# A change to a kernel

A Trainium2 kernel in Tile. Each change is traced through the code before it is run; then its result is given, and at the end why.

## The inputs

From the reference program:

~~~python
D_MODEL = 1024
BATCH = 1
SEQ = 512
DEPTH = 1
GRID_W = 64
CTX_LEN = 256
M_HEADS = 8
M_QK_DIM = 64
M_V_DIM = 128
M_QK = M_HEADS * M_QK_DIM
M_V = M_HEADS * M_V_DIM
M_CHUNK = 64
H_HEADS = 8
H_K_DIM = 128
H_V_DIM = 128
H_K = H_HEADS * H_K_DIM
H_V = H_HEADS * H_V_DIM
H_CHUNK = 16
FFN_HIDDEN = 2816
N_MOD = 9
EPS = 1e-6
PROJ_SIZES = (M_QK, M_QK, M_V, M_V, 2 * M_HEADS, 2 * M_HEADS,
              H_K, 2 * H_K, H_V, H_V, D_MODEL, D_MODEL)
ATTN_HEADS = 8
KV_HEADS = 2
HEAD_DIM = 64
Q_PER_KV = ATTN_HEADS // KV_HEADS
ATTN_WIDTH = ATTN_HEADS * HEAD_DIM
KV_WIDTH = KV_HEADS * HEAD_DIM
SSM_WIDTH = D_MODEL - ATTN_WIDTH
SSM_GROUP = 16
SSM_GROUPS = SSM_WIDTH // SSM_GROUP
SSM_STATE = 64
CMP_BLOCK = 32
CMP_STRIDE = 16
CMP_HIDDEN = 256
SEL_BLOCK = 64
SEL_TOPN = 16
WINDOW = 512
Q_BLOCK = 128
FORCE_SCORE = 1.0e4
ROPE_THETA = 10000.0
FFN_DIM = 2816
CONV_WIDTH = 3
NORM_EPS = 1e-6
IN_WIDTH = ATTN_WIDTH + 6 * KV_WIDTH + 3 * ATTN_HEADS + SSM_WIDTH
def setup_inputs(seed=0):
    out = dict(first_inputs(seed))
    for name, value in second_inputs(seed + 1).items():
        if name != "x":
            out[name + "_2"] = value
    return out
def setup_inputs(seed=0):
    import zlib
    import numpy as np
    out = dict(_drawn_inputs(seed))
    spreads = {}
    factors = {'lam_re_2': 200.0,
     'lam_im_2': 32.24,
     'log_step_2': 38.008,
     'b_re_2': 36.68,
     'b_im_2': 38.072,
     'c_re_2': 37.624,
     'c_im_2': 37.152}
    for name, (base, spread) in spreads.items():
        noise = np.random.default_rng([zlib.crc32(name.encode()), seed]).standard_normal(out[name].shape)
        drawn = base * np.exp(spread * noise) if base else spread * noise
        out[name] = jnp.asarray(drawn.astype(out[name].dtype))
    for name, factor in factors.items():
        out[name] = (out[name] * factor).astype(out[name].dtype)
    return out
~~~

## The kernel

This version passes the check below. Parts that the changes do not touch are left out, as marked.

~~~python
from contextlib import ExitStack, contextmanager
import numpy as np
import concourse.bass as bass
import concourse.tile as tile
from concourse import mybir
from concourse.masks import make_identity
F32 = mybir.dt.float32
F32R = mybir.dt.float32r
BF16 = mybir.dt.bfloat16
I32 = mybir.dt.int32
U8 = mybir.dt.uint8
AF = mybir.ActivationFunctionType
# ... lines 13 to 22 left out
def _vec_items(i):
    yield "cv", np.concatenate([_cols(i["c"]), _cols(i["c_ctx"]), _cols(i["c_2"])], 1)
    yield "ada_b", _cols(i["ada_b"])
    yield "ada_b2", _cols(i["b_ada_2"])
    b = i["mix_b_in"][0]
    yield "b_mix", _cols(np.concatenate([b[0:1024], b[2048:3072], b[3104:6176], b[7200:10272]]))
    z = np.zeros(24, np.float32)
    yield "b_if", _cols(np.concatenate([b[3072:3080], z, b[3080:3088], z, b[3088:3096], z, b[3096:3104], z]))
    yield "lbl", np.concatenate([_cols(i["hgrn_lb_logits"][d, j]) for j in (0, 1) for d in (0, 1)], 1)
    yield "g_mn", _cols(i["mlstm_norm"])
    yield "g_hn", _cols(i["hgrn_norm"])
    cw = i["conv_w_2"][0]
    yield "cw", np.concatenate([_cols(cw[t]) for t in range(3)], 1)
    yield "cb", _cols(i["conv_b_2"])
    yield "g_attn", _cols(i["attn_norm_g_2"])
    yield "g_ssm", _cols(i["ssm_norm_g_2"])
    yield "b_glu", _cols(i["b_glu_2"])
    yield "pe_k", _cols(i["pe_k_2"])
    yield "pe_v", _cols(i["pe_v_2"])
    yield "lam_re", _cols(i["lam_re_2"])
    yield "lam_im", _cols(i["lam_im_2"])
    yield "lstep", np.repeat(i["log_step_2"].reshape(16, 2), 64, axis=1).T
    yield "g_ffn1", _cols(i["ffn1_norm"])
    yield "g_mix", _cols(i["mix_norm"])
    yield "g_ffn2", _cols(i["ffn2_norm"])
    yield "g_final", _cols(i["final_norm"])
    yield "g_n1", _cols(i["norm1_g_2"])
    yield "g_n2", _cols(i["norm2_g_2"])
    yield "g_nf", _cols(i["normf_g_2"])
def _layout(i):
# ... lines 53 to 57 left out
    out["vec"] = np.concatenate([a for _, a in items], 1)
# ... lines 59 to 76 left out
    out["ada_r"] = rows(i["ada_w"][0][:, 2 * D :])
    out["ada_r2"] = rows(i["w_ada_2"][0])
# ... lines 79 to 125 left out
class Net:
    bg = None
    kinds = {}
    def __init__(self, tc, ins, offs):
        self.tc, self.nc, self.ins, self.offs = tc, tc.nc, ins, offs
        self.uid = 0
        self.bgs = ExitStack()
    def nm(self, p):
        self.uid += 1
        return f"{p}_{self.uid}"
# ... lines 136 to 138 left out
    def pool(self, **k):
        if k.get("space") != bass.MemoryType.DRAM:
            k["reuse_waits"] = "tile"
        return self.tc.tile_pool(**k)
    def setup(self, es):
        nc, tc = self.nc, self.tc
        self.cp = cp = es.enter_context(self.pool(name="const", bufs=1))
        self.wp = es.enter_context(self.pool(name="wts", bufs=3))
        self.xp = es.enter_context(self.pool(name="xres", bufs=1))
        self.hp = es.enter_context(self.pool(name="hp", bufs=8))
        self.pp = es.enter_context(self.pool(name="psum", bufs=1, space=PSUM))
        self.dp = es.enter_context(self.pool(name="spill", bufs=1, space=bass.MemoryType.DRAM))
        self.vec = cp.tile(list(self.ins["vec"].shape), F32, name="vec")
        nc.sync.dma_start(self.vec, self.ins["vec"])
# ... lines 153 to 162 left out
        self.mod2 = cp.tile([128, 6, KT], F32, name="mod2")
# ... lines 164 to 170 left out
    def split_w(self, raw, shape, pool=None):
# ... lines 172 to 176 left out
        nc.vector.tensor_tensor(lo, raw, hi.bitcast(F32), ALU.subtract)
# ... lines 178 to 220 left out
    def ada_product(self, w, outs, bias, chunk, b, tag):
# ... lines 222 to 225 left out
        row = self.adp.tile([2, 256], F32, tag="arow", name=self.nm("arow"), bufs=1)
# ... lines 227 to 233 left out
    def c_rows(self, ids):
        nc = self.nc
        t = self.adp.tile([128, len(ids), D], F32, tag="crow", name=self.nm("crow"), bufs=1)
        for i, ci in enumerate(ids):
            nc.sync.dma_start(t[:, i], self.ins["c_rows"][ci].partition_broadcast(128))
        nc.scalar.activation(t, t, AF.Silu)
        return t
    def ada_steps(self, src, bias, ids, jobs, done=None):
        nc = self.nc
        cr = self.c_rows(ids)
        todo = [(c, b0 + b, b, outs) for c, b0, outs in jobs for b in range(4)]
        def load(i):
            if i < len(todo):
                w = self.adp.tile([128, 2, D], F32, tag="araw", name=self.nm("araw"), bufs=2)
                nc.sync.dma_start(w, src[todo[i][1]])
                return w
        w = load(0)
        for i, (c, _, b, outs) in enumerate(todo):
            nxt = load(i + 1)
            for n, o in enumerate(outs):
                for h in range(2):
                    k = 2 * b + h
# ... lines 256 to 262 stand in the diff
                if done:
                    done(c)
            w = nxt
    @contextmanager
    def rank(self, n):
# ... lines 268 to 276 stand in the diff
        self.bg = None
        self.bgs.close()
    def ssq(self, width, pool=None, tag="tok"):
        acc, rs = [(pool or self.hp).tile([128, T], F32, tag=tag, name=self.nm(n)) for n in ("ssum", "rs")]
        return dict(acc=acc, rs=rs, width=width)
    def ssq_add(self, st, src, sl, k, eng=None, scale=1.0):
        nc = self.nc
        acc = st["acc"][:, sl]
        with self.rank(-100):
# ... lines 286 to 316 left out
    def new_xm(self, es):
        self.xmt = self.xm_tiles(T, "xm", es.enter_context(self.pool(name="xmx", bufs=1, side="right")))
# ... lines 319 to 323 left out
    def norm_tile(self, xm, x, rs, a, sh, k, sl, pool=False):
# ... lines 325 to 328 left out
        if pool:
# ... lines 330 to 332 left out
            nc.vector.tensor_tensor(lo, t, hi.bitcast(F32), ALU.subtract)
        else:
            nc.vector.scalar_tensor_tensor(t, x, ak, rs[:, sl], ALU.mult, ALU.mult)
            nc.scalar.activation(hi, t, AF.Identity, bias=sk)
            nc.vector.scalar_tensor_tensor(lo, t, sk, hi.bitcast(F32), ALU.add, ALU.subtract)
# ... lines 338 to 344 left out
    HALVES = (slice(0, TC), slice(TC, T))
    def ffn(self, segs, w_in, w_out, act=None, group0=None, tail=None, nlast=2):
        nc = self.nc
        NG = 11
        def act_in(j, ps, hs):
            for si, (xm, wd, _, _) in enumerate(segs):
                if act is not None:
                    sa = act(ps[si][0], ps[si][1], j)
                else:
                    sa = self.tp.tile([128, T], F32, tag="sq", name=self.nm("sa"), bufs=4)[:, :wd]
                    nc.scalar.activation(sa, ps[si][0], AF.Silu)
                    nc.vector.tensor_tensor(sa, sa, ps[si][1], ALU.mult)
# ... lines 357 to 371 stand in the diff
                ps = self.in_psum(segs)
                if j == 0:
                    for si, (xm, wd, _, _) in enumerate(segs):
                        for sl in self.HALVES[: wd // TC]:
                            for k in range(KT):
                                xh, xl = [a[:, sl] for a in xm[k]]
                                for ai in range(2):
                                    p, (wh, wl) = ps[si][ai][:, sl], ws[ai][k]
                                    nc.tensor.matmul(p, wh, xh, start=k == 0, stop=False)
                                    nc.tensor.matmul(p, wl, xh, start=False, stop=False)
                            for k in range(KT):
                                for ai in range(2):
                                    nc.tensor.matmul(ps[si][ai][:, sl], ws[ai][k][0], xm[k][1][:, sl], start=False,
                                                     stop=k == KT - 1)
                else:
                    for ai in range(2):
# ... lines 388 to 395 stand in the diff
            w = lambda n: [(wh[:, n * 128 : n * 128 + 128], wl[:, n * 128 : n * 128 + 128]) for wh, wl in ww]
            for n2 in range(0, KT, 2):
                for si, (_, wd, res, gt) in enumerate(segs):
                    po = None
                    for n in (n2, n2 + 1):
                        if wd == T or n == n2:
                            po = self.bank("o", [128, 2, 256] if wd < T else [128, 512])
# ... lines 403 to 415 stand in the diff
                for si in reversed(range(len(segs))):
                    _, wd, res, gt = segs[si]
                    for sl in self.HALVES[: wd // TC]:
                        xs = [(a[:, sl], b[:, sl]) for a, b in hs[si]]
                        for n in range(KT):
                            p = self.bank("au"[n % 2])[:, :TC]
                            c = slice(n * 128, n * 128 + 128)
                            self.mm3(p, [(a[:, c], b[:, c]) for a, b in ww], xs)
                            r = res[n][:, sl]
                            nc.vector.scalar_tensor_tensor(r, p, gt[:, n : n + 1], r, ALU.mult, ALU.add)
                            tail(si, n, sl)
        hs = []
        for gi in range(NG):
# ... lines 429 to 437 stand in the diff
    def in_psum(self, segs):
        ps = []
        for seg in segs:
            if seg[1] == T:
                ps.append([self.bank(tg) for tg in "au"])
            else:
                pc = self.bank("c", [128, 2, 256])
                ps.append([pc[:, 0], pc[:, 1], pc.rearrange("p a t -> p (a t)")])
        return ps
    def block1_ffn1(self):
        nc, tc = self.nc, self.tc
        with ExitStack() as es:
            pool = lambda **k: es.enter_context(self.pool(**k))
            self.kinds = dict(u="a", c="p", o="t")
            self.tp = pool(name="tmp", bufs=2, side="right")
            segs = [(self.xm, T, None, None), (self.cm, TC, None, None)]
            with self.pool(name="start", bufs=4) as sp, self.pool(name="adas", bufs=2, side="right") as self.adp:
                group0 = self.ffn1_start(self.xmt, self.cmt, segs, sp)
            self.adp = self.bgs.enter_context(self.pool(name="ada", bufs=2, side="right"))
            self.gate_bounds()
            self.hhp = pool(name="hid", bufs=6)
            hx = self.cp.tile([128, 2, KT], F32, name="hgate1")
            mx, mc = self.modx, self.modc
            def done(c):
                if c == 2:
# ... lines 463 to 469 stand in the diff
                    st[si] = self.ssq(D)
                self.ssq_add(st[si], (self.xk, self.hr)[si][n][:, sl], sl, n, nc.vector if sl.start else nc.gpsimd)
                if n == KT - 1:
                    ps = self.bank("o")
                    self.ssq_rstd(st[si], sl, ps)
            self.ffn([(segs[0][0], T, self.xk, hx[:, 0]), (segs[1][0], TC, self.hr, hx[:, 1])],
                     self.ins["ffn1_in"], self.ins["ffn1_out"], group0=group0, tail=tail, nlast=3)
            g = self.v("g_mix")
            self.norm_mod(self.cmt, self.hr, st[1]["rs"], self.coef(g, mc[:, 4]), mc[:, 3], self.HALVES[:1])
            self.norm_mod(self.xmt, self.xk, st[0]["rs"], self.coef(g, mx[:, 4]), mx[:, 3], self.HALVES)
    def ffn1_start(self, xm, cm, segs, sp):
        nc = self.nc
        aw, g = self.ins["ada_w"], self.v("g_ffn1")
        self.xk = [self.xr[:, k] for k in range(KT)]
        araw, wraw = {}, {}
        def ld(b):
            for c in (1, 0):
                p = (self.adp, 2) if b == 0 else (sp, 5)
                araw[c, b] = p[0].tile([128, KT, 256], F32, tag="araw", name=self.nm("araw"), bufs=p[1])
                nc.sync.dma_start(araw[c, b], aw[c * 4 + b])
        def ldw(b):
            wraw[b] = self.load_w(self.ins["ffn1_in"][0:4][:, :, 2 * b : 2 * b + 2].rearrange("j p k m -> p j k m"), [4, 2, 128])
        for k in range(0, KT, 4):
            nc.sync.dma_start(self.xr[:, k : k + 4], self.ins["x"][k : k + 4].rearrange("k p t -> p k t"))
# ... lines 494 to 502 left out
        for k in range(0, KT, 2):
            nc.sync.dma_start(hr[k // 2], self.ins["ctx"][k : k + 2].rearrange("k p t -> p k t"))
# ... lines 505 to 511 left out
        full, half = slice(0, T), slice(0, TC)
# ... lines 513 to 517 left out
        ps = [self.in_psum(segs) for _ in range(2)]
# ... lines 519 to 536 left out
        def ctx(b):
            for c in [c for c in (1, 0) if (c, b) in cacc]:
                self.ada_finish([cacc[c, b]], [self.modc[:, c]], "ada_b", c, b, "o")
            s2 = slice(2 * b, 2 * b + 2)
# ... lines 541 to 544 left out
        for b in range(4):
            rest = [c for c in (1, 0) if (c, b) not in on_pe]
            for c in (1, 0):
                if c not in rest:
                    self.ada_product(araw[c, b], [self.modx[:, c], self.modc[:, c]], "ada_b", c, b, "o")
            accs = [self.ada_dot(araw[c, b], 0) for c in rest]
            for c, acc in zip(rest, accs):
                self.ada_finish([acc], [self.modx[:, c]], "ada_b", c, b, "o")
            ws[b] = self.split_w(wraw[b], [4, 2, 128])
            s2 = slice(2 * b, 2 * b + 2)
# ... lines 555 to 557 left out
            for c in rest:
                cacc[c, b] = self.ada_dot2(araw[c, b], 1, self.adp)
# ... lines 560 to 573 left out
    def mix_consts_in(self, tp):
# ... lines 575 to 591 left out
        nc.vector.tensor_tensor(self.m8, e16, e8, ALU.subtract)
# ... lines 593 to 595 left out
        nc.vector.tensor_tensor(self.mU, e8, self.mL, ALU.subtract)
# ... lines 597 to 602 left out
    def gate_bounds(self):
# ... lines 604 to 608 left out
        for j in range(2):
            nc.vector.tensor_tensor(e[:, j], l[:, j], m, ALU.subtract)
# ... lines 611 to 624 left out
    def mix_w(self, j):
        h, l = self.weights(self.ins["mix_fm"][j], [KT, 128])
        return [(h[:, k], l[:, k]) for k in range(KT)]
    def proj(self, w, seg, halves=False, tag="p"):
# ... lines 629 to 631 left out
        for sl in self.HALVES if halves else (slice(0, wd),):
            self.mm3(ps[:, sl], w, [[a[:, sl] for a in x] for x in xs], int(halves))
        return ps
    def vproj(self, src, bias, pool, tag, ones_col, nbs=range(4), bufs=6):
        nc = self.nc
        wd = 130 if ones_col else 128
        v = [pool.tile([128, 2 * len(nbs), wd], F32, tag=tag, name=self.nm("v"), bufs=bufs) for _ in range(6)]
# ... lines 639 to 655 left out
        for ni, nb in enumerate(nbs):
            bt = self.tp.tile([128, 256], F32, tag="vb", name=self.nm("vb"))
            nc.sync.dma_start(bt, self.ins["mix_vb"][bias, nb * 256 : nb * 256 + 256].partition_broadcast(128))
# ... lines 659 to 674 left out
    def hgrn_dir(self, h, d, q):
# ... lines 676 to 692 left out
        G = w.tile([128, 64, 9], F32, tag="w9", bufs=1, name=self.nm("G"))
# ... lines 694 to 717 left out
        lo, hi = slice(0, 4), slice(4, 8)
# ... lines 719 to 758 left out
    def hgrn_head(self, h, v):
# ... lines 760 to 771 left out
        X, Z, Y1, Y2 = [self.bank("a") for _ in range(4)]
        flat = [[D2[d][i].rearrange("p b e -> p (b e)") for i in range(2)] for d in range(2)]
        for Y, (qf, kf) in ((Y1, flat[0]), (Y2, flat[1])):
            for c in range(4):
                cs = slice(c * 128, c * 128 + 128)
                mm(Y[:, cs], kf[:, cs], qf[:, cs], start=True, stop=True)
        (Qf, Kf, pf, sf, _, _), (Qb, Kb, pb, sb, _, _) = D2
        for lv, dst, hb in ((3, X, 128), (2, X, 64), (1, X, 32), (0, Z, 128)):
# ... lines 780 to 791 left out
            for c in range(4):
                for b in range(128 // hb):
                    bs = slice(c * 128 + b * hb, c * 128 + b * hb + hb)
# ... lines 795 to 836 left out
        po = self.bank("o", [128, 4, 128])
        for c in range(4):
            cs = slice(c * 128, c * 128 + 128)
            mm(po[:, c], at[:, cs], v[c][:, h], start=True, stop=False)
            mm(po[:, c], QE[0][:, cs], S[0][:, c], start=False, stop=False)
            mm(po[:, c], QE[1][:, cs], S[1][:, 3 - c], start=False, stop=True)
        o = self.hp.tile([128, 4, 128], F32, tag="tok", name=self.nm("hh"))
        for c in range(4):
            nc.scalar.activation(o[:, c], po[:, c], AF.Square, accum_out=self.ssh[:, c, h : h + 1])
        nc.scalar.activation(o, po, AF.Copy)
        return o
    def block1_hgrn(self):
        tc, nc = self.tc, self.nc
        with self.pool(name="vh", bufs=1) as vp:
            with self.pool(name="xperm", bufs=16) as self.wk:
                v = self.vproj(self.ins["mix_hv"], 1, vp, "hv", False)
            with self.pool(name="wk", bufs=2) as self.wk:
                self.hh = [self.hgrn_head(h, v) for h in range(8)]
    def mlstm_rows(self, rp):
# ... lines 856 to 860 left out
        I_, Fg = row("gi"), row("gf")
# ... lines 862 to 871 left out
        nc.vector.scalar_tensor_tensor(Fg, Fg, 0.0, e, ALU.min, ALU.subtract)
# ... lines 873 to 879 left out
        nc.vector.tensor_tensor(a, I_, b, ALU.subtract)
# ... lines 881 to 888 left out
        for c in range(4):
            cs = slice(c * 128, c * 128 + 128)
            nc.vector.tensor_tensor_scan(M[:, cs], a[:, cs], a[:, cs], m_[:, c : c + 1], ALU.max, ALU.max)
            l = slice(c * 128 + 127, c * 128 + 128)
# ... lines 893 to 897 left out
        nc.vector.tensor_tensor(dec, m_[:, 0:4], ML, ALU.subtract)
        nc.scalar.activation(dec, dec, AF.Exp)
        wi, ws = [self.hp.tile([128, T], F32, tag="tok", name=self.nm("wis"))[:NR] for _ in range(2)]
        fl = Fg[:, :T]
        for c in range(4):
            cs = slice(c * 128, c * 128 + 128)
# ... lines 904 to 930 left out
        for d in range(2):
# ... lines 932 to 934 left out
            nc.vector.tensor_tensor(self.MS[64 + 32 * d : 72 + 32 * d], src, hi.bitcast(F32), ALU.subtract)
# ... lines 936 to 974 left out
    def mlstm_half(self, hf):
# ... lines 976 to 992 left out
        v = self.vproj(self.ins["mix_mv"], 0, w, "mv", True, (2 * hf, 2 * hf + 1))
# ... lines 994 to 1001 left out
        for d in range(2):
            order = (0, 1, 2) if d == 0 else (3, 2, 1)
            hs = slice(hf * 4, hf * 4 + 4)
# ... lines 1005 to 1011 left out
            for p in range(2):
                p0 = self.bank("t", [128, 130])
                p1 = self.bank("o", [128, 3, 130])
                for hh in range(2):
                    h4 = p * 2 + hh
                    rs = slice(hh * 64, hh * 64 + 64)
# ... lines 1018 to 1027 left out
        for h4 in range(4):
            h = hf * 4 + h4
            p, bs = h4 // 2, slice(h4 % 2 * 64, h4 % 2 * 64 + 64)
            P = self.bank("P")
            for c in range(4):
                cs = slice(c * 128, c * 128 + 128)
                mm(P[:, cs], k[p][bs, cs], q[p][bs, cs], start=True, stop=True)
            H = w.tile([128, 4, 2, 130], F32, tag="H", name=self.nm("H"))
            for d in range(2):
# ... lines 1037 to 1040 left out
                for c in range(4):
                    cs = slice(c * 128, c * 128 + 128)
                    nc.scalar.activation(A[:, cs], B[:, cs], AF.Exp, bias=self.TS[:, d, c, 0, h : h + 1], scale=-1.0)
                nc.vector.tensor_tensor(A, A, P, ALU.mult)
                for c in range(4):
                    cs = slice(c * 128, c * 128 + 128)
                    po = self.bank("tp"[c % 2], [128, 2, 130])
                    mm(po[:, 1], q[p][bs, cs], C[p, d][bs, c if d == 0 else 3 - c], start=True, stop=True)
                    mm(po[:, 0], A[:, cs], v[c][:, h4], start=True, stop=True)
                    nc.scalar.activation(H[:, c, d], po[:, 1], AF.Copy, scale=self.TS[:, d, c, 1, h : h + 1])
                    nc.vector.tensor_tensor(H[:, c, d], H[:, c, d], po[:, 0], ALU.add)
# ... lines 1052 to 1063 left out
    def block1_mlstm(self):
        tc, nc = self.tc, self.nc
        with self.pool(name="wkm", bufs=2, side="right") as self.wk:
# ... lines 1067 to 1071 left out
    def split(self, pool, tag, src, bufs):
        hl = [pool.tile([128, T], F32R, tag=tag, name=self.nm("sp"), bufs=bufs) for _ in range(2)]
        self.split_into(hl, src)
        return hl
    def split_into(self, hl, src):
        self.nc.scalar.activation(hl[0], src, AF.Copy)
        self.nc.vector.tensor_tensor(hl[1], src, hl[0].bitcast(F32), ALU.subtract)
    def mix_heads(self, w):
        nc = self.nc
        bm = self.v("b_mix")
        hm, hh = [], []
        for kind, tok, j, gain, out, ss in ((1, self.hh, self.HG, "g_hn", hh, self.ssh), (0, self.hm, self.MO, "g_mn", hm, self.ssm)):
# ... lines 1084 to 1106 left out
        return hm, hh
    def block1_merge(self, xd):
        nc, tc = self.nc, self.tc
        bm = self.v("b_mix")
        with self.pool(name="wkf", bufs=2) as w, self.pool(name="ht", bufs=32) as self.ht:
            hm, hh = self.mix_heads(w)
            mg = []
            for n in range(KT):
                parts = []
                for j, pw, hv in ((self.GM, "proj_m", hm), (self.GH, "proj_h", hh)):
# ... lines 1117 to 1119 left out
                    h_, l_ = self.weights(self.ins[pw][n], [KT, 128])
# ... lines 1121 to 1131 left out
    def out_proj(self, name, xs, gate, a, sh, ks=range(KT)):
# ... lines 1133 to 1135 left out
        for sl in self.HALVES:
            for i, n in enumerate((6, 7, 0, 1, 2, 3, 4, 5) if sl.start else range(KT)):
                h, l = held.pop(n) if n in held else self.weights(self.ins[name][n], [KT, 128])
# ... lines 1139 to 1147 left out
    def block1_mix(self):
        nc, tc = self.nc, self.tc
        with self.pool(name="mc", bufs=1) as self.mc, self.pool(name="tmpm", bufs=2) as self.tp:
# ... lines 1151 to 1154 left out
            with self.pool(name="mp", bufs=1, side="right") as self.mp:
                self.kinds = dict(o="t")
                with self.pool(name="rows", bufs=1, side="right") as rp:
                    self.mlstm_rows(rp)
                self.mix_consts()
                self.block1_hgrn()
                self.kinds = dict(P="p", o="a")
                self.block1_mlstm()
            self.cms.close()
            self.kinds = {}
            self.block1_merge(xd)
    def block1_ffn2(self):
        nc, tc = self.nc, self.tc
        with ExitStack() as es:
# ... lines 1169 to 1183 stand in the diff
                    st[:] = self.ssq(D), self.ssq(D)
                x = self.xk[n][:, sl]
                self.ssq_add(st[0], x, sl, n, nc.gpsimd)
                self.ssq_add(st[1], x, sl, n, nc.vector, scale=self.v("g_final")[:, n : n + 1])
                if n == KT - 1:
                    with self.rank(-100):
                        self.final_rstd(st, sl)
            self.ffn([(self.xm, T, self.xk, hx)], self.ins["ffn2_in"], self.ins["ffn2_out"], tail=tail, nlast=3)
            gf = self.v("g_final")
            a = self.coef(self.v("g_n1"), self.mod2[:, 1])
            nc.vector.tensor_tensor(a, a, gf, ALU.mult)
            self.norm_mod(self.xmt, self.xk, st[1]["rs"], a, self.mod2[:, 0], self.HALVES, range(KT))
            self.rx = st[0]["rs"]
    def final_rstd(self, st, sl):
        nc = self.nc
        ps = [self.bank("o") for _ in range(2)]
# ... lines 1200 to 1211 left out
    def run(self, out):
        with ExitStack() as es:
            self.setup(es)
            with ExitStack() as self.xs, ExitStack() as self.xs2:
                self.new_xm(self.xs)
                with ExitStack() as self.cms:
                    cp = self.cms.enter_context(self.pool(name="cmx", bufs=1, side="right"))
# ... lines 1219 to 1227 left out
    def s5_tables(self, w, tag):
        nc = self.nc
        G, N = 16, 128
        TT, mult, add, sub = nc.vector.tensor_tensor, ALU.mult, ALU.add, ALU.subtract
# ... lines 1232 to 1235 left out
                return w.tile(list(shape), F32, name=f"s5s{cnt[0]}", tag=tag, bufs=2)
            if hp:
                return self.hp.tile(list(shape), F32, tag="tok", name=f"s5s{cnt[0]}")
            return w.tile(list(shape), F32, name=f"s5s{cnt[0]}", tag=f"s5s{cnt[0]}", bufs=1)
        lr, li = self.v("lam_re"), self.v("lam_im")
        step, mag, th, n = sm(), sm(), sm(), sm()
        nc.scalar.activation(step, self.v("lstep"), AF.Exp)
        TT(mag, lr, step, mult)
        r8 = sm()
# ... lines 1245 to 1255 stand in the diff
        hp = sm((N, 1))
        nc.vector.memset(hp, float(np.pi / 2))
        nc.scalar.activation(ab, th, AF.Abs)
        nc.scalar.activation(u_im, th, AF.Sin)
        nc.scalar.activation(u_re, ab, AF.Sin, bias=hp[:, 0:1], scale=-1.0)
        P = [sm((N, G, 9)), sm((N, G, 9))]
        nc.vector.memset(P[0][:, :, 0], 1.0)
        nc.vector.memset(P[1][:, :, 0], 0.0)
        TT(P[0][:, :, 1], mag, u_re, mult)
        TT(P[1][:, :, 1], mag, u_im, mult)
        t1, t2 = sm(), sm()
        def cmul(o, a, b):
            TT(t1, a[0], b[0], mult)
            TT(t2, a[1], b[1], mult)
            TT(o[0], t1, t2, sub)
            TT(t1, a[0], b[1], mult)
            TT(t2, a[1], b[0], mult)
            TT(o[1], t1, t2, add)
# ... lines 1274 to 1279 stand in the diff
        TT(t2, li, li, mult)
        TT(den, t1, t2, add)
        nc.vector.reciprocal(den, den)
        TT(t1, nre, lr, mult)
# ... lines 1284 to 1289 stand in the diff
        TT(fim, fim, den, mult)
        bcw = sm((N, 2, G, 16))
        nc.sync.dma_start(bcw, self.ins["s5"][0:2].rearrange("x p g c -> p x g c"))
        cpad = sm((N, 2, G, 32))
        nc.gpsimd.memset(cpad, 0.0)
        for i in range(2):
            nc.sync.dma_start(cpad[:, i, :, 0:16], self.ins["s5"][2 + i])
        nc.vector.tensor_scalar(cpad[:, 1, :, 0:16], cpad[:, 1, :, 0:16], -1.0, None, mult)
        c3 = lambda a: a.unsqueeze(2).broadcast_to([N, G, 16])
        BB = [sm((N, G, 16), True), sm((N, G, 16), True)]
        tb = sm((N, G, 16), True)
        for o, (x, y), op in ((BB[0], (0, 1), sub), (BB[1], (1, 0), add)):
# ... lines 1302 to 1312 stand in the diff
        pw = U[-1]
        tr = sm((N, G, 32), True)
        m = 1
        while m < 64:
            b_ = [a.unsqueeze(2).broadcast_to([N, G, m]) for a in pw]
            lo = [r[:, :, 0:m] for r in rot]
            hi = [r[:, :, m : 2 * m] for r in rot]
            t = tr[:, :, 0:m]
# ... lines 1321 to 1326 stand in the diff
            m *= 2
            if m < 64:
# ... lines 1329 to 1334 stand in the diff
        for i in range(2):
            nc.gpsimd.dma_start(self.s5d["rot"][i], rot[i])
        nc.gpsimd.dma_start(self.s5d["r8"], r8)
        b4 = [a.unsqueeze(2).broadcast_to([N, G, 8, 16]) for a in BB]
        c4 = [cpad[:, x, :, 0:16].unsqueeze(2).broadcast_to([N, G, 8, 16]) for x in range(2)]
# ... lines 1340 to 1362 stand in the diff
                tt = w.tile([N, 4, N], F32, tag="s5e", name=self.nm("s5e"), bufs=2)
                nc.scalar.activation(tt, pt, AF.Copy)
                nc.gpsimd.dma_start(self.s5d["bin"][part, :, q4 * 4 : q4 * 4 + 4], tt)
            for b2 in range(2):
                pt = self.bank(tag, [N, 4, N])
                for x in range(4):
                    for gq in range(4):
                        g = (b2 * 4 + x) * 4 + gq
                        rows = slice(g % 2 * 64, g % 2 * 64 + 64)
                        nc.tensor.matmul(pt[32 * gq : 32 * gq + 32, x], cpad[rows, part, g // 2],
                                         W1[rows, g // 2].rearrange("p t c -> p (t c)"), start=True, stop=True)
                dst = krow if part == 0 else ksum
# ... lines 1375 to 1379 left out
            for x in range(4):
                nc.tensor.transpose(pt[:, x], ksum[:, b2 * 4 + x], self.ident)
            nc.scalar.activation(kr[:, b2 * 16 : b2 * 16 + 16].rearrange("p (x g) c -> p x g c", x=4),
                                 pt.rearrange("p x (g c) -> p x g c", g=4)[:, :, :, 0:16], AF.Copy)
        zt = sm((N, 512), True)
        nc.gpsimd.memset(zt, 0.0)
        for t in range(8):
            r = 16 * (t + 1)
            nc.gpsimd.dma_start(self.s5d["m"][0:r, t], kr[N - r :].rearrange("p g c -> p (g c)"))
# ... lines 1389 to 1395 stand in the diff
        TT, mult, add, sub = nc.vector.tensor_tensor, ALU.mult, ALU.add, ALU.subtract
        mm, gp = nc.tensor.matmul, nc.gpsimd
        N, G = 128, 4
        d = self.s5d
        r8 = wl.tile([N, 16], F32, name="r8", bufs=1)
        nc.sync.dma_start(r8, d["r8"])
        def load(q):
            gs, cs = slice(q * G, q * G + G), slice(q * 128, q * 128 + 128)
            t = lambda shape, tag, n: (self.wp if tag[0] == "w" else wl).tile([N] + shape, F32, tag=tag, name=self.nm(n))
# ... lines 1405 to 1408 left out
            nc.sync.dma_start(bi, d["bin"][:, :, gs].rearrange("x p g n -> p x g n"))
            nc.sync.dma_start(rot, d["rot"][:, :, gs].rearrange("x p g n -> p x g n"))
            nc.sync.dma_start(M, d["m"][:, :, cs].rearrange("p t (g c) -> p t g c", g=8))
            nc.sync.dma_start(co, d["out"][:, :, gs].rearrange("x p g n -> p x g n"))
            dsk = wl.tile([64, 128], F32, tag="dsk", name=self.nm("dsk"))
            nc.sync.dma_start(dsk, self.ins["d_skip"][0, cs].partition_broadcast(64))
            return bi, co, M, rot, dsk, zq
        for q in range(4):
# ... lines 1417 to 1425 left out
            gp.tensor_tensor(z3, z3, dsk.rearrange("j (g c) -> j g c", g=8).unsqueeze(2).broadcast_to([64, 8, 8, 16]), mult)
            dec = wl.tile([N, G, 64], F32, tag="dec", name=self.nm("dec"))
            gp.tensor_copy(dec, r8[:, q * G : q * G + G].unsqueeze(2).broadcast_to([N, G, 64]))
            gp.memset(dec[:, :, 0], 0.0)
            pin = self.bank("s", [N, 2, G, 64])
            for part in range(2):
                for x in range(G):
                    for par in range(2):
                        rows = slice(64 * par, 64 * par + 64)
                        mm(pin[rows, part, x], bi[:, part, x, rows], u[:, 2 * x + par], start=True, stop=True)
# ... lines 1436 to 1439 left out
            TT(x_, pin, bc(c), mult)
            TT(t1, pin, bc(s_), mult)
            TT(x_[:, 0], x_[:, 0], t1[:, 1], add)
            TT(x_[:, 1], x_[:, 1], t1[:, 0], sub)
# ... lines 1444 to 1447 left out
            gp.memset(S[:, :, :, 0], 0.0)
            t1 = wl.tile([N, 2, G, 64], F32, tag="xt", name=self.nm("xt"))
            TT(S[:, :, :, 1:], x_, bc(c), mult)
            gp.tensor_tensor(t1, x_, bc(s_), mult)
            TT(S[:, 0, :, 1:], S[:, 0, :, 1:], t1[:, 1], sub)
            TT(S[:, 1, :, 1:], S[:, 1, :, 1:], t1[:, 0], add)
            yield
            rows = [slice(par * 64, par * 64 + 64) for par in range(2)]
# ... lines 1456 to 1463 left out
            for par in range(2):
                TT(zq[:, par::2], z3[:, par::2], py[rows[par]], add)
# ... lines 1466 to 1469 left out
            yield
    def in2_w(self, j):
        h, l = self.weights(self.ins["in2_fm"][j], [KT, 128])
# ... lines 1473 to 1488 left out
    def vtok2(self, nb, pool=None):
        ww = []
        for kh in range(2):
            h, l = self.weights(self.ins["in2_v"][nb, kh], [4, 256], pool)
            ww += [(h[:, k], l[:, k]) for k in range(4)]
        yield
        for c2 in range(2):
# ... lines 1496 to 1499 left out
            yield ps
# ... lines 1501 to 1507 left out
    def compress(self, xk, xv, w):
# ... lines 1509 to 1516 left out
        for i4 in range(8):
            wt = []
            for n in ("w_ck1", "w_cv1"):
                t = w.tile([128, 2, 256], F32, tag="wc1", name=self.nm("wc1"), bufs=4)
                nc.sync.dma_start(t, self.ins[n][i4 * 2 : i4 * 2 + 2].rearrange("i p n -> p i n"))
# ... lines 1522 to 1535 left out
        for b, n in enumerate(("w_ck2", "w_cv2")):
            nc.sync.dma_start(w2[:, b], self.ins[n].rearrange("i p n -> p i n"))
        return ht, w2
    def attn_operands(self, wl, w):
        nc = self.nc
        mm = nc.tensor.matmul
        N = 128
# ... lines 1543 to 1545 left out
        for br in range(2):
            r = self.rope(self.proj2(self.in2_w(6 + br)), w)
            kk = []
            for g in range(2):
                kh = wl.tile([N, T], F32R, name=f"kh{br}{g}")
                kl = wl.tile([N, T], F32R, name=f"kl{br}{g}")
                own, oth = slice(64 * g, 64 * g + 64), slice(64 - 64 * g, 128 - 64 * g)
                nc.scalar.activation(kh[own], r[own], AF.Copy)
                nc.scalar.activation(kh[oth], r[own], AF.Copy)
                nc.vector.tensor_tensor(kl[own], r[own], kh[own].bitcast(F32), ALU.subtract)
# ... lines 1556 to 1563 left out
        for g in range(2):
# ... lines 1565 to 1569 left out
            for half in range(2):
                rs = slice(64 * half, 64 * half + 64)
                nc.vector.tensor_copy(kh[rs, 0:31], src)
                nc.vector.tensor_tensor(kl[rs, 0:31], src, kh[rs, 0:31].bitcast(F32), ALU.subtract)
            kcs.append((kh, kl))
        VB = []
# ... lines 1576 to 1585 left out
        for p in range(4):
            r = self.rope(self.proj2(self.in2_w(2 + p)), w)
            for e in range(2):
                t = wl.tile([N, T], F32R, name=f"qs{2 * p + e}")
                own, oth = slice(64 * e, 64 * e + 64), slice(64 - 64 * e, 128 - 64 * e)
                nc.scalar.activation(t[own], r[own], AF.Copy)
                nc.vector.tensor_tensor(t[oth], r[own], t[own].bitcast(F32), ALU.subtract)
                qs.append(t)
        wg = w.tile([N, KT, 24], F32, tag="wg", name="wg", bufs=1)
        nc.sync.dma_start(wg, self.ins["in2_g"])
# ... lines 1596 to 1598 left out
        nc.vector.tensor_tensor(gl, wg, gh.bitcast(F32), ALU.subtract)
# ... lines 1600 to 1606 left out
        gt = wl.tile([N, 4, 8, 3], F32, name="gt")
        nc.scalar.activation(gt.rearrange("p c h b -> p c (h b)"), pt, AF.Copy)
# ... lines 1609 to 1612 left out
        bufs = w.tile([N, 2, 2, T], F32, tag="flat", name="pcw", bufs=1)
# ... lines 1614 to 1626 left out
        for g, (sc, s) in enumerate(pcw):
# ... lines 1628 to 1634 left out
            nc.vector.tensor_tensor(s, s, m.unsqueeze(3).broadcast_to([N, 4, 4, 32]), ALU.subtract)
# ... lines 1636 to 1639 left out
            nc.vector.tensor_tensor(m, m, gt[:, :, 4 * g : 4 * g + 4, 0], ALU.mult)
            nc.vector.tensor_tensor(s, s, m.unsqueeze(3).broadcast_to([N, 4, 4, 32]), ALU.mult)
        PC = []
        for g, (_, s) in enumerate(pcw):
# ... lines 1644 to 1649 left out
        V = wl.tile([N, 4, 256], F32, name="V")
        v0 = self.vtok2(0)
        next(v0)
# ... lines 1653 to 1660 left out
        return qs, ks, V, VB, PC, gt, idr, mask
    def attn_heads(self, ops, w, oT, between):
        nc = self.nc
        mm = nc.tensor.matmul
        N = 128
        qs, ks, V, VB, PC, gt, idr, mask = ops
        ev = 0
        for p in range(4):
            between(p)
            po = self.bank("o", [N, T])
            g = p // 2
            heads = [(2 * p + e, slice(64 * e, 64 * e + 64)) for e in range(2)]
            for br in range(2):
                kh, kl = ks[br][g]
                PT = []
                for h, _ in heads:
                    pT = w.tile([N, 10, N], F32, tag="PT", name=self.nm("PT"), bufs=4)
                    for cs in ((0, 1), (2,), (3,)):
# ... lines 1679 to 1697 left out
                        for i, c in enumerate(cs):
                            nk = 128 * (c + 1)
                            nc.gpsimd.tensor_scalar(P[:, i, :nk], P[:, i, :nk], st[:, 3, i : i + 1], gt[:, c, h, 1 + br : 2 + br],
# ... lines 1701 to 1712 left out
                if br == 0:
                    for h, rows in heads:
                        mm(po[rows], VB[g][:, h % 4], PC[g], start=True, stop=False)
                vo = br * 128 + g * 64
                for c in range(4):
                    for j in range(c + 1):
                        for (h, rows), pT in zip(heads, PT):
                            mm(po[rows, c * 128 : c * 128 + 128], V[:, j, vo : vo + 64], pT[:, c * (c + 1) // 2 + j],
                               start=False, stop=br == 1 and c == 3 and j == 3)
            nc.scalar.activation(oT[p], po, AF.Copy)
    def mix2_norm(self, xs, gain, pool, tag, bufs):
        nc = self.nc
        st = self.ssq(512, self.tp)
        out = [[pool.tile([128, T], F32R, tag=tag, name=self.nm("cat"), bufs=bufs) for _ in range(2)] for _ in range(4)]
# ... lines 1727 to 1735 left out
    def block2_mix(self):
        nc, tc = self.nc, self.tc
        with self.pool(name="awl", bufs=1) as wl:
            z2 = self.dp.tile([64, 8, 512], F32, name="z2")
            self.kinds = {}
            with self.pool(name="vw", bufs=2) as w:
                zt = [self.hp.tile([128, 512], F32, tag="tok", name=self.nm("zt")) for _ in range(4)]
                vs = [self.vtok2(1, w), self.vtok2(2)]
                for v in vs:
                    next(v)
                for c2 in range(2):
                    for nb, v in enumerate(vs):
                        ps = next(v)
# ... lines 1749 to 1755 left out
            with self.pool(name="aw", bufs=2) as w:
                self.rot = w.tile([128, 128], F32, name="rot", bufs=1)
                nc.sync.dma_start(self.rot, self.ins["rot"])
                self.cos = w.tile([128, T], F32, name="cos", bufs=1)
                nc.sync.dma_start(self.cos, self.ins["rope"][0])
                self.sin = w.tile([128, T], F32, name="sin", bufs=1)
                nc.sync.dma_start(self.sin, self.ins["rope"][1])
                ops = self.attn_operands(wl, w)
            self.xs.close()
            oT, yT = self.oT, _ = [[self.hp.tile([128, T], F32, tag="tok", name=self.nm("oT")) for i in range(4)] for _ in range(2)]
            with self.pool(name="awc", bufs=2) as w, ExitStack() as es:
                self.kinds = dict(s="p", o="p")
                s5 = self.s5_scan(z2, es.enter_context(self.pool(name="s5l", bufs=2, side="right")), yT)
                def between(p):
                    next(s5)
                    next(s5)
                    if p == 3:
                        for _ in s5:
# ... lines 1774 to 1776 left out
                        self.tp = self.glus.enter_context(self.pool(name="glu", bufs=2, side="right"))
# ... lines 1778 to 1780 left out
    def glu(self, yT):
# ... lines 1782 to 1785 left out
        for n in range(4):
            h, l = self.weights(self.ins["w_glu"][n], [4, 128])
# ... lines 1788 to 1793 left out
    def block2_merge(self):
        self.kinds = {}
        with self.pool(name="tmpc", bufs=2) as self.tp, self.pool(name="cat", bufs=8) as cat:
            xs = self.mix2_norm(self.oT, "g_attn", cat, "cat", 8) + self.sm
            self.out_proj("w_o", xs, self.mod2[:, 2], self.coef(self.v("g_n2"), self.mod2[:, 4]), self.mod2[:, 3],
# ... lines 1799 to 1807 left out
    def block2_ffn(self, out):
        nc, tc = self.nc, self.tc
        with ExitStack() as es:
            pool = lambda **k: es.enter_context(self.pool(**k))
# ... lines 1812 to 1831 left out
            self.ffn([(self.xm, T, self.xk, self.mod2[:, 5])], self.ins["up"], self.ins["down"],
# ... lines 1833 to 1840 left out
def kernel(**inputs):
    import concourse.bacc as bacc
    from concourse.bass_utils import run_bass_kernel_spmd
    arrays, offs = _layout(inputs)
    nc = bacc.Bacc("TRN2", target_bir_lowering=False, num_devices=1)
    feeds, ins = {}, {}
    for name, a in arrays.items():
        feeds[f"in_{name}_dram"] = a
        ins[name] = nc.dram_tensor(f"in_{name}_dram", a.shape, mybir.dt.from_np(a.dtype), kind="ExternalInput").ap()
    out = nc.dram_tensor("out_0_dram", (KT, 128, T), F32, kind="ExternalOutput").ap()
    with tile.TileContext(nc, schedule_with_timeline_sim=True) as tc:
        Net(tc, ins, offs).run(out)
    r = run_bass_kernel_spmd(nc, [feeds], core_ids=[0])
    return r.results[0]["out_0_dram"].reshape(D, T).T[None]
~~~

## The check

Each version is built for the chip and then run in the instruction-level simulator with its race detector on. The run must end, and the outputs must be finite and agree with the reference within bounds. A version can fail by a data race, a semaphore race, a deadlock, NaN or inf, wrong values, a read of memory that it has not written, or a refusal by the build. The simulator fills memory that was never written with NaN and refuses most reads of bytes that still belong to an earlier tile. Tile gives a tile its slot at its first write; tiles of one tag take their slots in the order in which the code first writes them, while other ready work may be reordered; a deadlock over slots is found when the kernel is built.

## Change 1, to the kernel above

~~~diff
--- before.py
+++ after.py
@@ -256,7 +256,7 @@
                     junk = self.adp.tile([128, D], BF16, tag="ajunk", name=self.nm("ajunk"), bufs=1)
                     nc.vector.scalar_tensor_tensor(junk, w[:, h], 1.0, cr[:, n], ALU.mult, ALU.mult,
                                                    accum_out=o[:, k : k + 1])
-                yield
+                    yield
             if b == 3:
                 for o in outs:
                     nc.vector.tensor_tensor(o, o, self.v(bias, c * KT, KT), ALU.add)
@@ -268,9 +268,11 @@
         self.tc.cur_priority += n
         yield
         self.tc.cur_priority -= n
-    def tick(self):
+    def tick(self, n=1):
         if self.bg is not None:
-            next(self.bg, None)
+            with self.tc.issue_after(self.anchor.ins):
+                for _ in range(n):
+                    next(self.bg, None)
     def drain(self):
         for _ in self.bg or ():
             pass
@@ -357,15 +359,14 @@
                 hh = self.hhp.tile([128, wd], F32R, tag=f"hh{si}", name=self.nm("hh"), bufs=6)
                 hl = self.hhp.tile([128, wd], F32R, tag=f"hl{si}", name=self.nm("hl"), bufs=6)
                 nc.scalar.activation(hh, sa, AF.Copy)
-                nc.vector.tensor_tensor(hl, sa, hh.bitcast(F32), ALU.subtract)
+                self.anchor = nc.vector.tensor_tensor(hl, sa, hh.bitcast(F32), ALU.subtract)
                 hs[si].append((hh, hl))
         def stage_in(gi):
             hs = [[] for _ in segs]
             for jj, j in enumerate((gi * 2, gi * 2 + 1)):
                 if gi == 0 and group0 is not None:
                     act_in(j, group0[jj], hs)
-                    self.tick()
-                    self.tick()
+                    self.tick(4)
                     continue
                 ww = [self.weights(w_in[2 * j + ai], [KT, 128]) for ai in range(2)]
                 ws = [[(wh[:, k], wl[:, k]) for k in range(KT)] for wh, wl in ww]
@@ -388,8 +389,7 @@
                         for si, (xm, wd, _, _) in enumerate(segs):
                             self.mm3(ps[si][ai], ws[ai], xm)
                 act_in(j, ps, hs)
-                self.tick()
-                self.tick()
+                self.tick(4)
             return hs
         def stage_out(gi, hs):
             ww = [self.weights(w_out[gi * 2 + jj], [D]) for jj in range(2)]
@@ -403,13 +403,14 @@
                         p = po if wd == T else po[:, n - n2]
                         self.mm3(p, w(n), hs[si])
                         if wd == T:
-                            nc.vector.scalar_tensor_tensor(res[n], p, gt[:, n : n + 1], res[n], ALU.mult, ALU.add)
+                            self.anchor = nc.vector.scalar_tensor_tensor(res[n], p, gt[:, n : n + 1], res[n],
+                                                                         ALU.mult, ALU.add)
                     if wd < T:
                         for n in (n2, n2 + 1):
-                            nc.vector.scalar_tensor_tensor(res[n], po[:, n - n2], gt[:, n : n + 1], res[n],
-                                                           ALU.mult, ALU.add)
+                            self.anchor = nc.vector.scalar_tensor_tensor(res[n], po[:, n - n2], gt[:, n : n + 1], res[n],
+                                                                         ALU.mult, ALU.add)
                 if n2 % 4 == 2:
-                    self.tick()
+                    self.tick(3)
         def finish(gi, hs):
             with self.pool(name="wlast", bufs=4, side="right") as wl:
                 ww = [self.weights(w_out[gi * 2 + jj], [D], wl if jj < 4 else None) for jj in range(2 * nlast)]
@@ -429,9 +430,6 @@
             if gi == NG - 1:
                 self.drain()
             hs.append(stage_in(gi))
-            if gi == 1:
-                self.tick()
-                self.tick()
             if 0 < gi <= NG - nlast:
                 stage_out(gi - 1, hs[gi - 1])
         finish(NG - nlast, [sum(h, []) for h in zip(*hs[-nlast:])])
@@ -463,7 +461,11 @@
                     nc.vector.tensor_scalar(hx[:, 0], mx[:, 2], 0.5, None, ALU.mult)
                     nc.vector.tensor_scalar(hx[:, 1], mc[:, 2], 0.5, None, ALU.mult)
             jobs = [(c, 4 * c - 8, (mx[:, c], mc[:, c]) if c < 5 else (mx[:, c],)) for c in range(2, 9)]
-            self.bg = self.ada_steps(self.ins["ada_r"], "ada_b", (0, 1), jobs, done)
+            jobs2 = [(c, 4 * c, (self.mod2[:, c],)) for c in range(6)]
+            def bg():
+                yield from self.ada_steps(self.ins["ada_r"], "ada_b", (0, 1), jobs, done)
+                yield from self.ada_steps(self.ins["ada_r2"], "ada_b2", (2,), jobs2)
+            self.bg = bg()
             st = [None, None]
             def tail(si, n, sl):
                 if st[si] is None:
@@ -1169,15 +1171,10 @@
             pool = lambda **k: es.enter_context(self.pool(**k))
             self.kinds = dict(u="a", s="p", o="t")
             self.tp, self.hhp = pool(name="tmp", bufs=2, side="right"), pool(name="hid", bufs=6)
-            self.adp = self.bgs.enter_context(self.pool(name="ada", bufs=2, side="right"))
             s5p = self.bgs.enter_context(self.pool(name="s5t", bufs=1, side="right"))
             hx = self.cp.tile([128, KT], F32, name="hgate2")
             nc.vector.tensor_scalar(hx, self.modx[:, 8], 0.5, None, ALU.mult)
-            jobs = [(c, 4 * c, (self.mod2[:, c],)) for c in range(6)]
-            def bg():
-                yield from self.ada_steps(self.ins["ada_r2"], "ada_b2", (2,), jobs)
-                yield from self.s5_tables(s5p, "s")
-            self.bg = bg()
+            self.bg = self.s5_tables(s5p, "s")
             st = [None, None]
             def tail(si, n, sl):
                 if st[0] is None:
@@ -1245,11 +1242,13 @@
         nc.scalar.activation(r8, mag, AF.Exp, scale=8.0)
         nc.scalar.activation(mag, mag, AF.Exp)
         TT(th, li, step, mult)
+        yield
         big = 1.5 * 2.0 ** 23
         nc.vector.tensor_scalar(n, th, 1.0 / (2 * np.pi), big, mult, add)
         nc.vector.tensor_scalar(n, n, big, None, sub)
         for c in (6.28125, 0.00193500518798828125, 3.0199159819567e-7):
             nc.vector.scalar_tensor_tensor(th, n, -c, th, mult, add)
+        yield
         lim = 3.1415925
         nc.vector.tensor_scalar(th, th, lim, -lim, ALU.min, ALU.max)
         u_re, u_im, ab = sm(), sm(), sm()
@@ -1274,6 +1273,7 @@
         at = lambda k: (P[0][:, :, k], P[1][:, :, k])
         for k in range(2, 9):
             cmul(at(k), at(k // 2), at(k - k // 2))
+            yield
         nre, den, fre, fim = sm(), sm(), sm(), sm()
         nc.vector.tensor_scalar(nre, P[0][:, :, 1], 1.0, None, sub)
         TT(t1, lr, lr, mult)
@@ -1284,6 +1284,7 @@
         TT(t2, P[1][:, :, 1], li, mult)
         TT(fre, t1, t2, add)
         TT(fre, fre, den, mult)
+        yield
         TT(t1, P[1][:, :, 1], lr, mult)
         TT(t2, nre, li, mult)
         TT(fim, t1, t2, sub)
@@ -1302,11 +1303,13 @@
             TT(o, bcw[:, x], c3(fre), mult)
             TT(tb, bcw[:, y], c3(fim), mult)
             TT(o, o, tb, op)
+            yield
         U = [(u_re, u_im)]
         for _ in range(3):
             o = (sm(), sm())
             cmul(o, U[-1], U[-1])
             U.append(o)
+            yield
         rot = [sm((N, G, 64), tag="s5r") for _ in range(2)]
         nc.vector.memset(rot[0][:, :, 0], 1.0)
         nc.vector.memset(rot[1][:, :, 0], 0.0)
@@ -1321,6 +1324,7 @@
             TT(hi[0], lo[0], b_[0], mult)
             TT(t, lo[1], b_[1], mult)
             TT(hi[0], hi[0], t, sub)
+            yield
             TT(hi[1], lo[0], b_[1], mult)
             TT(t, lo[1], b_[0], mult)
             TT(hi[1], hi[1], t, add)
@@ -1329,6 +1333,7 @@
                 o = (sm(), sm())
                 cmul(o, pw, pw)
                 pw = o
+            yield
         dt = lambda shape, nm: self.dp.tile(shape, F32, name=nm)
         self.s5d = dict(rot=dt([2, N, G, 64], "s5rot"), r8=dt([N, G], "s5r8"), bin=dt([2, N, G, N], "s5bin"),
                         out=dt([2, N, G, N], "s5out"), m=dt([N, 8, 512], "s5m"))
@@ -1340,23 +1345,19 @@
         pin = [p[:, :, 7::-1].unsqueeze(3).broadcast_to([N, G, 8, 16]) for p in P]
         pout = [p[:, :, 1:9].unsqueeze(3).broadcast_to([N, G, 8, 16]) for p in P]
         gp = nc.gpsimd.tensor_tensor
-        yield
-        def big4(x, y, part, s0, s1):
-            o = w.tile([N, G, 8, 16], F32, tag="s5b", name=self.nm("s5b"), bufs=2)
-            t = w.tile([N, G, 8, 16], F32, tag="s5b", name=self.nm("s5b"), bufs=2)
-            if part == 0:
-                gp(o, x[0], y[0], mult)
-                gp(t, x[1], y[1], mult)
-                gp(o, o, t, s0)
-            else:
-                gp(o, x[0], y[1], mult)
-                gp(t, x[1], y[0], mult)
-                gp(o, o, t, s1)
-            return o
+        def quarter(o, x, y, part, s0, s1, q4):
+            gs = slice(4 * q4, 4 * q4 + 4)
+            t = w.tile([N, 4, 8, 16], F32, tag="s5q", name=self.nm("s5q"), bufs=2)
+            gp(o[:, gs], x[0][:, gs], y[part][:, gs], mult)
+            TT(t, x[1][:, gs], y[1 - part][:, gs], mult)
+            gp(o[:, gs], o[:, gs], t, (s0, s1)[part])
+        big = lambda: w.tile([N, G, 8, 16], F32, tag="s5b", name=self.nm("s5b"), bufs=2)
         krow, ksum = [sm((N, 8, N), tag="s5r") for _ in range(2)]
         for part in range(2):
-            W1 = big4(pin, b4, part, sub, add)
+            W1 = big()
             for q4 in range(4):
+                quarter(W1, pin, b4, part, sub, add, q4)
+                yield
                 pt = self.bank(tag, [N, 4, N])
                 for x in range(4):
                     nc.tensor.transpose(pt[:, x], W1[:, q4 * 4 + x].rearrange("p t c -> p (t c)"), self.ident)
@@ -1389,7 +1390,10 @@
             if r < N:
                 nc.gpsimd.dma_start(self.s5d["m"][r:, t], zt[r:])
         for part in range(2):
-            o = big4(pout, c4, part, add, sub)
+            o = big()
+            for q4 in range(4):
+                quarter(o, pout, c4, part, add, sub, q4)
+                yield
             nc.gpsimd.dma_start(self.s5d["out"][part], o.rearrange("p g t c -> p g (t c)"))
     def s5_scan(self, z2, wl, yT):
         nc = self.nc
~~~

### Trace

1. Diff in order.
   - `ada_steps`: `yield` moves into the `h` loop. It touches `w`, `cr`, `junk` and `o[:, k]`.
   - `tick(n)`: up to n `next` calls under `issue_after(self.anchor.ins)`.
   - `act_in`: `self.anchor` becomes the VectorE subtract that writes `hl`.
   - `stage_in`: `tick(4)` replaces two ticks, on both the `group0` path and the weight path.
   - `stage_out`: the residual updates become anchors, and `tick()` becomes `tick(3)`.
   - `ffn` main loop: the `if gi == 1` block with two ticks is removed.
   - `block1_ffn1`: `bg` chains the `ada_r` jobs with the `ada_r2` jobs that fill `mod2`.
   - `block1_ffn2`: pool `ada` and the `ada_r2` jobs go; `bg` is only `s5_tables`.
   - `s5_tables`: many yields added; `big4` becomes `big` plus `quarter`, with new tag `s5q`, and half of each product moves from GpSimd to VectorE.

2. How many `next` calls does one `ada_steps` job now need? `todo` holds four entries per job, b = 0 to 3. For c = 2 the outs are `(mx[:, c], mc[:, c])`, so two outs and two values of h.
   - Old text: one yield per out, 2 per entry, 8 per job.
   - New text: one yield per (out, h), 4 per entry, 16 per job.
   - The n-th `next` stops at the n-th yield; `c_rows` and the loads run within the first call. Yield 16 is at b = 3, n = 1, h = 1, directly after the last product.
   - The lines `if b == 3:`, the bias add and `done(c)` come after that yield, so they are created by `next` number 17. In the old text they came with number 9.

3. What does `done(2)` supply? It writes `hx[:, 0]` from `mx[:, 2]` and `hx[:, 1]` from `mc[:, 2]`, each times 0.5. `hx` is a `const` pool tile named `hgate1`, created in `block1_ffn1` with no other write in the printed lines. `self.ffn` receives `hx[:, 0]` and `hx[:, 1]` as the `gt` of its two segments. The first use of `gt` is in `stage_out(0, ...)`, in `scalar_tensor_tensor(res[n], p, gt[:, n : n + 1], res[n], ...)` at n2 = 0.

4. How many `next` calls precede that use? The condition `0 < gi <= NG - nlast`, with NG = 11 and nlast = 3, makes gi = 1 the first trip that calls `stage_out`.
   - gi = 0: `group0` is not None, so jj = 0 and jj = 1 each call `tick(4)`: 8.
   - gi = 1: j = 2 and j = 3 each call `tick(4)` after `act_in`: 8 more, 16 in total.
   - The old block at gi = 1 stood between `stage_in` and `stage_out`; it is gone, so nothing is added.
   - `stage_out(0)` at n2 = 0 emits n = 0 and n = 1 for segment 0, and the pair for segment 1, before any tick, because `if n2 % 4 == 2` first holds at n2 = 2. At n2 = 2 the updates for n = 2 and 3 also come before `tick(3)`.
   The old count was 4 + 4 + 2 = 10 against a need of 9. The new count is 16 against a need of 17.

5. Could another printed line advance the generator sooner? `self.bg = bg()` is assigned after `ffn1_start` and `gate_bounds`, so no earlier call can reach it. `yield from` passes each inner yield straight out and skips none. `drain` runs only at gi = 10. `weights` and `mm3` are in left-out lines; the old arithmetic, 8 ticks plus a special 2 for a need of 9, fits a count with no hidden ticks. So the reads of `hx` at n = 0 to 3 stand in program order before the only writes.

6. Does Tile repair the order? Dependencies follow from tracing order: a read traced before the write becomes a write-after-read, so the later write waits for the read. `issue_after` only adds edges from later background instructions to an earlier anchor, and cannot move the write ahead. The bytes of `hgate1` therefore hold no value when the VectorE update reads its per-partition scalar. The memory is never written under that name before the read.

7. Background products: does the chained `ada_r2` job upset the slots? `crow` has bufs 1 and drops from two rows (8 KiB) to one (4 KiB); the slot takes the larger size. The first `crow` has all its readers traced before the second generator starts. `araw` with bufs 2 gives a slot back after its products, in order. The outs of `ada_r2` have one element, so `cr[:, 0]` is the row of id 2. `mod2` is filled no later than the drain of this ffn, before `block1_ffn2` reads `self.mod2[:, 1]`. This closes.

8. Anchors: is `self.anchor` defined at the first tick? `act_in` precedes every `stage_in` tick and assigns it. In `stage_out`, one update precedes each `tick(3)`. The edges lie on VectorE and point to older instructions, so no cycle arises from them.

9. `s5_tables` in ffn2: `hp` tiles of tag `tok` (8 buffers) live across more yields. The only printed `tok` user in this ffn is `tail`, which calls `ssq` in `finish`, after `drain`. `quarter` with part = 0 gives x0·y0 and x1·y1; with part = 1 it gives x0·y1 and x1·y0; the final op is `(s0, s1)[part]`, the same algebra as `big4`. `t` covers 4 × 8 × 16 × 4 = 2048 bytes, two buffers, against about 22 KiB freed with `araw`, `crow` and `ajunk`. VectorE and GpSimd both read SBUF operands, and the `t` dependence between them is tracked. `W1` quarters match the groups transposed after each yield, and the `krow` matmuls come after all four. This closes.

10. Weighing: the count of 16 against 17 is met on every schedule, because it is fixed when the Python code traces the kernel. The first ffn's first residual update reads `hgate1` before any write. The failure is expected as a read of never-written memory; NaN in the residual would be its consequence, and a build refusal of an unwritten tile is a smaller possibility.

Verdict before the run: it reads memory that it has not written, or goes out of bounds (chance of passing: 3 in 100).

### Result

The version read memory that it had not written, or went out of bounds.

~~~text
RuntimeError: Attempt to read data for sbuf tensor hgate1_734 (id: 113) accessed memory that's uninitialized
~~~

## Trying a fix

Steps 2 to 4 hold: the uninitialized `hgate1_734` (id 113) is `hx`, read by `stage_out(0)` after 16 `next` calls, while `done(2)` needs number 17. One repair is to supply one more call at gi = 1, between `stage_in` and `stage_out`; the finer yields and `tick(4)` can stay.

~~~diff
--- before.py
+++ after.py
@@ -431,4 +431,6 @@
                 self.drain()
             hs.append(stage_in(gi))
+            if gi == 1:
+                self.tick()
             if 0 < gi <= NG - nlast:
                 stage_out(gi - 1, hs[gi - 1])
~~~

Calls before the first `gt` read become 8 + 8 + 1 = 17; the last one traces the bias add, `done(2)` and one product of the next job. Its anchor is the older `hl` subtract, so no cycle arises, and no pool grows. In `block1_ffn2` the call only advances `s5_tables` by one yield. The margin is exactly zero but fixed at tracing. The remaining risk is a second fault in the chained jobs or `quarter`, which the first may have hidden. Chance of passing: 88 in 100.

The patched version passed the check.

The patched version passed, so 17 calls before the first `gt` read are enough, and no second fault showed in the chained jobs or `quarter`. It was not run on a chip. The patch cures the fault by placing the write first in program order. It takes back one of the two removed ticks at gi = 1 and keeps the rest of the change. The place of the call is a choice: any call added after the first `act_in`, which assigns `self.anchor`, and before `stage_out(0)` would also make 17, so "at gi = 1, between `stage_in` and `stage_out`" is stricter than the fault requires. The zero margin breaks if one more yield is added on the way to `done(2)`, or if one call before the first read of `gt` is removed.

## Why change 1 failed

The deciding rule comes from the code and from the way Tile tracks accesses: a value made by a background generator exists for Tile only from the `next` call that traces its write, and Tile orders accesses as they are traced. Before the change, the two extra ticks at gi = 1 gave 10 calls against a need of 9. A chip would be harmed too: by the code, the product added to the residual would be scaled by whatever bytes `hgate1` held.

The trace in hindsight. Steps 3 and 4 and the count of 17 in step 2 decided it. Step 5 infers from the old arithmetic that the left-out lines hold no ticks; the refused read and the pass with one call more agree with that. Step 10 left a build refusal as a smaller possibility; the message is a refused read of uninitialised data. Step 2 is wrong in one detail: only `load(0)` and `load(1)` run within the first call, and the later loads run in later calls; no load yields, so its count of 17 stands. The opening words of the try, "Steps 2 to 4 hold", are therefore true of the counts but not of that detail.

To carry over. When the yields of a generator that feeds a foreground loop change, or the calls that advance it change, recount the `next` calls needed to trace each write, and compare them with the calls made before the first read of what it writes. A write that stands after a yield needs one call more than the yields before it.
